# A change to a kernel

A Trainium2 kernel in raw Bass. Each change is traced through the code before it is run; then its result is given, and at the end why.

## The inputs

From the reference program:

~~~python
D_MODEL = 1024
BATCH = 1
SEQ = 256
DEPTH = 1
HEAD_DIM = 64
SWA_Q_HEADS = 8
SWA_KV_HEADS = 2
SWA_GROUP = SWA_Q_HEADS // SWA_KV_HEADS
WINDOW = 128
DIFF_HEADS = 4
DIFF_V_DIM = 2 * HEAD_DIM
SWA_WIDTH = SWA_Q_HEADS * HEAD_DIM
DIFF_WIDTH = DIFF_HEADS * DIFF_V_DIM
MIX_WIDTH = SWA_WIDTH + DIFF_WIDTH
QA_COLS = SWA_Q_HEADS * HEAD_DIM
KA_COLS = SWA_KV_HEADS * HEAD_DIM
VA_COLS = SWA_KV_HEADS * HEAD_DIM
QB_COLS = DIFF_HEADS * 2 * HEAD_DIM
KB_COLS = DIFF_HEADS * 2 * HEAD_DIM
VB_COLS = DIFF_HEADS * DIFF_V_DIM
IN_COLS = QA_COLS + KA_COLS + VA_COLS + QB_COLS + KB_COLS + VB_COLS
IN_SPLITS = (QA_COLS, QA_COLS + KA_COLS, QA_COLS + KA_COLS + VA_COLS,
             QA_COLS + KA_COLS + VA_COLS + QB_COLS,
             QA_COLS + KA_COLS + VA_COLS + QB_COLS + KB_COLS)
Q_BLOCK = 128
D_FF = 4 * D_MODEL
CONV_WIDTH = 3
EPS = 1e-6
N_HEADS_DIL = 8
N_HEADS_SB = 8
D_DIL = N_HEADS_DIL * HEAD_DIM
D_SB = N_HEADS_SB * HEAD_DIM
D_MIX = D_DIL + D_SB
def setup_inputs(seed=0):
    out = dict(first_inputs(seed))
    for name, value in second_inputs(seed + 1).items():
        if name != "x":
            out[name + "_2"] = value
    return out
def setup_inputs(seed=0):
    import zlib
    import numpy as np
    out = dict(_drawn_inputs(seed))
    spreads = {}
    factors = {'diff_lq1': 8.0,
     'conv_b': 3.266,
     'b_ada_2': 3.531,
     'g_mix_2': 8.0,
     'g_dil_out_2': 8.0,
     'g_sb_out_2': 8.0,
     'g_ffn_2': 7.718,
     'g_final_2': 2.86}
    for name, (base, spread) in spreads.items():
        noise = np.random.default_rng([zlib.crc32(name.encode()), seed]).standard_normal(out[name].shape)
        drawn = base * np.exp(spread * noise) if base else spread * noise
        out[name] = __import__('jax').numpy.asarray(drawn.astype(out[name].dtype))
    for name, factor in factors.items():
        out[name] = (out[name] * factor).astype(out[name].dtype)
    return out
~~~

## The kernel

This version passes the check below. Parts that the changes do not touch are left out, as marked.

~~~python
import math
from contextlib import ExitStack
import numpy as np
import concourse.bass as bass
from concourse import mybir
def alibi_slopes(n):
    def pow2(m):
        return [2.0 ** (-8.0 * (i + 1) / m) for i in range(m)]
    if math.log2(n).is_integer():
        return pow2(n)
    c = 2 ** int(math.floor(math.log2(n)))
    return sorted(pow2(c) + pow2(2 * c)[0::2][: n - c], reverse=True)
def two_block_kernel(nc, a, out):
# ... lines 14 to 21 left out
    P = 128
    D = a["x"].shape[2]
    S = a["x"].shape[1]
    T = S // P
    KD = D // P
    HD = 64
    HALF = 512
# ... lines 29 to 31 left out
    NEXP = a["w_gate_2"].shape[1]
    FE = a["w_gate_2"].shape[3]
    KE = FE // P
# ... lines 35 to 40 left out
    ADA_W = 1024
# ... lines 42 to 48 left out
    SWA_Q, SWA_KV, DIFF_H, DIL_H, SB_H, WINDOW = 8, 2, 4, 8, 8, 128
# ... lines 50 to 52 left out
    LANES = 3
    SLOT_N = 2 * LANES
    SLOT_W = 4096
    N_IN = 0
    IN_CHUNKS = -(-a["w_in"].shape[2] // HALF)
    N_OUT = N_IN + IN_CHUNKS
# ... lines 59 to 61 left out
    N_OUT2 = N_IN2 + IN2_CHUNKS
# ... lines 63 to 68 left out
    with ctx:
        places = {}
        def sb(name, shape, dt=f32):
# ... lines 72 to 74 left out
        def rounded_view(name, shape):
            return nc.alloc_sbuf_tensor_at(name + "_r", shape, f32r, offset=places[name])
        def sem(name):
            return ctx.enter_context(nc.semaphore(name))
        ring = sb("ring", [P, SLOT_N, SLOT_W])
        x = sb("x_tok", [P, T, D])
        hn = sb("hn", [P, T, D])
        hT = sb("hT", [P, KD, S])
        mix = sb("mix", [P, T, D])
        scratch = sb("scratch", [P, 7168])
        kT = sb("kT", [P, 8, S])
        vt = sb("v_tok", [P, T, D])
        bias = sb("bias", [P, 12, S])
        post_attn = sb("post_attn", [P, D])
        post_ffn = sb("post_ffn", [P, D])
        final_g = sb("final_g", [P, D])
        vec = sb("vec", [P, 3, P])
        ident = sb("ident", [P, P])
        from_here = sb("from_here", [P, P])
        before = sb("before", [P, P])
# ... lines 95 to 109 left out
        ms = cell(10)
# ... lines 111 to 119 stand in the diff
        nm = cell(2 * T, 8)
# ... lines 121 to 133 left out
        subc = cell(1)
# ... lines 135 to 139 left out
        PT = scratch[:, 6144:7168].rearrange("p (r n) -> p r n", r=2)
        ada = scratch[:, 0:ADA]
        halves_of_kT = kT[:, :, :].rearrange("p (b k) s -> p b (k s)", b=2)
# ... lines 143 to 151 stand in the diff
        junk = final_g[:, :]
        rows2 = kT[:, :, :].rearrange("p (t k) s -> p t (k s)", t=T)
# ... lines 154 to 171 left out
        el, el2, first = (piece(T, NEXP) for _ in range(3))
# ... lines 173 to 201 left out
        PS = [ctx.enter_context(nc.psum_tensor(f"bank{i}", [P, HALF], f32)) for i in range(8)]
        R_C, R_PRE, R_FPRE, R_MIX, R_FFN, R_SWA, R_DIL, R_SB, R_SUB = 0, 8, 16, 24, 32, 40, 44, 48, 52
# ... lines 204 to 223 left out
        s_wlo = sem("s_wlo")
# ... lines 225 to 238 stand in the diff
        s_sc = [sem("s_sc1"), sem("s_sc2")]
        s_log = [sem("s_log1"), sem("s_log2")]
# ... lines 241 to 251 left out
        s_proj = [sem("s_proj1"), sem("s_proj2")]
        s_half = sem("s_half")
        s_xsum = sem("s_xsum")
        s_sq = [sem("s_sq1"), sem("s_sq2"), sem("s_sq3")]
# ... lines 256 to 264 left out
        s_rfree = sem("s_rfree")
# ... lines 266 to 316 left out
        def split_view(lane, n=HALF):
            return [ring_r[:, place, :].rearrange("p (k n) -> p k n", n=n) for place in (LANES + lane, lane)]
        def split_part(n, part):
            lane = n % LANES
            def view(tensor, place):
                if n == N_IN + IN_CHUNKS - 1:
                    tiles = tensor[:, place, :].rearrange("p (k n) -> p k n", n=HALF)
                    return tiles[:, part * KD // 2:(part + 1) * KD // 2, 0:S]
                return tensor[:, place, part * SLOT_W // 2:(part + 1) * SLOT_W // 2]
            return view(ring, lane), view(ring_r, LANES + lane), view(ring_r, lane)
        QB0 = SWA_Q * HD + 2 * SWA_KV * HD
# ... lines 328 to 338 stand in the diff
            items2 += [(3 * part, "q", ("pair", j * P, 8 * mine + 2 * j)) for j in range(4)]
            items2 += [(3 * part + 1, "k", (j * P, 4 * mine + j)) for j in range(4)]
            items2 += [(3 * part + 2, "vt", (t, HALF * mine)) for t in range(T)]
        ITEMS = [items1, items2]
        AHEAD = [6, 10]
        def item_bank(blk, n):
# ... lines 345 to 354 stand in the diff
            if n < N_OUT:
                return s_gemm[0], 1 + max(m for m, it in enumerate(items1) if it[0] <= n - N_IN)
# ... lines 357 to 384 left out
        UNITS = [units1, units2]
# ... lines 386 to 390 left out
        def out_bank(u):
            return PS[(6 if u["kind"] == "dil" else 4) + u["t"]]
# ... lines 393 to 399 stand in the diff
        def finishes(blk):
# ... lines 401 to 404 left out
        def taken(blk, kind, where, bank):
# ... lines 406 to 412 left out
            if kind == "v":
                _, cw, c0 = where
# ... lines 415 to 420 stand in the diff
            w_in = a["w_in"].rearrange("o (k p) n -> p (o k) n", p=P)
# ... lines 422 to 429 left out
            def load(slot, src, free):
                if free is not None:
                    sp.wait_ge(*free)
                dst = ring[:, slot, :].rearrange("p (k n) -> p k n", k=src.shape[1])
                if src.shape[2] < dst.shape[2]:
                    dst = dst[:, :, 0:src.shape[2]]
                sp.dma_start(dst, src).then_inc(loaded[slot], 16)
            def straight(n, src):
                load(n % LANES, src, consumed(n - LANES) if n >= LANES else None)
            xr = a["x"].rearrange("o (t p) d -> p (o t) d", p=P)
            for t in range(T):
                sp.dma_start(x[:, t, :], xr[:, t, :]).then_inc(s_x[t], 16)
            raw = chunk_view(0)
# ... lines 443 to 452 stand in the diff
            for c in range(2):
# ... lines 454 to 475 left out
            def extra_load(m):
                src = (w_gate[:, 2, :, :], w_gate[:, 3, :, :], w_eup[:, 2, :, :])[m]
                for n, (k0, place) in enumerate(EXTRA[m]):
                    k1 = EXTRA[m][n + 1][0] if n + 1 < len(EXTRA[m]) else KD
                    sp.dma_start(place[:, 0:k1 - k0, :], src[:, k0:k1, :]).then_inc(s_extra[m], 16)
            def extra_down(e):
                for n, (k0, place) in enumerate(EXTRA_DOWN[e]):
# ... lines 483 to 489 stand in the diff
            sp.wait_ge(s_proj[1], 2 * T)
            sp.wait_ge(s_mixed, 1)
            extra_load(1)
            sp.wait_ge(s_back, 4)
# ... lines 494 to 498 left out
            sp.wait_ge(s_eg, 2)
# ... lines 500 to 529 left out
        def _(pool):
            step = [0]
            norms = [0]
            def inverse_roots(count):
                for _ in range(count):
                    first, w = ROOTS[norms[0]]
                    norms[0] += 1
                    pool.wait_ge(s_ms, norms[0])
                    pool.tensor_tensor(rstd[:, first:first + w], ms[:, first:first + w], minus_half[:, 0:w],
                                       ALU.pow).then_inc(s_rs, 1)
            def then(ins):
                step[0] += 1
                ins.then_inc(s_pool, 1)
                pool.wait_ge(s_pool, step[0])
# ... lines 544 to 569 left out
            pool.affine_select(out=bias[:, 0:SWA_Q, :], in_=bias[:, 0:SWA_Q, :], compare_op=ALU.is_ge, fill=NEG,
                               base=WINDOW - 1 - P, pattern=[[0, SWA_Q], [1, S]],
# ... lines 572 to 581 stand in the diff
                    pool.wait_ge(s_sum, 2 * (ADA_EACH * r + c) + 2)
# ... lines 583 to 590 left out
            pool.memset(tiny, 0.0).then_inc(s_bias2, 1)
# ... lines 592 to 598 stand in the diff
            pool.dma_start(wr[:, :, NGRP:NGRP + NEXP], a["w_expert_2"].rearrange("o (k p) n -> p (o k) n", p=P),
# ... lines 600 to 604 left out
# ... lines 605 to 614 stand in the diff
                pe.wait_ge(s_wlo, n + 1 + more)
            def product(dst, lhs, rhs, start, stop, **flags):
                pe.matmul(dst, lhs[0], rhs[0], start=start, stop=False, **flags)
# ... lines 618 to 624 stand in the diff
                pe.wait_ge(s_evA[blk], (n + 1) // 2)
                pe.wait_ge(s_evV[blk], n // 2)
            def project(blk, n_base, n):
                items = ITEMS[blk]
                c, kind, where = items[n]
                tag = ("attn1", "attn2")[blk]
                split_ready(n_base + c)
                bank = item_bank(blk, n)
# ... lines 633 to 636 left out
                for k in range(KD):
                    if n == 0:
                        pe.wait_ge(s_hT[tag], k + 1)
# ... lines 640 to 652 left out
            def attention(blk, n_base, fill):
# ... lines 654 to 666 left out
                for i in range(len(units) + 2):
# ... lines 668 to 682 left out
                    if i >= 2:
# ... lines 684 to 694 left out
# ... lines 695 to 712 stand in the diff
            pe.transpose(PS[7][:, 0:P], stage[:, 0, :], ident[:, :])
            pe.transpose(PS[7][:, P:2 * P], stage[:, 1, :], ident[:, :])
            pe.transpose(PS[7][:, 2 * P:2 * P + 53], stage[0:53, 2, :], ident[0:53, 0:53]).then_inc(s_vecT, 1)
            turn("attn1", hn, range(T - 1, T))
            pe.wait_ge(s_vec, 1)
            def project_first(count):
                w = split_view(N_IN % LANES)
                for half in range(2):
                    pe.wait_ge(*((s_wlo_first, 1), (s_wlo, N_IN + 1))[half])
                    for n in range(count):
                        c, kind, where = items1[n]
                        assert c == 0 and kind == "q" and n < AHEAD[0]
                        for k in range(half * KD // 2, (half + 1) * KD // 2):
                            if n == 0:
                                pe.wait_ge(s_hT["attn1"], k + 1)
                            last = product(item_bank(0, n)[:, 0:S], both(w, k, where[1], P), tiles("attn1", k),
                                           start=(k == 0), stop=(k == KD - 1))
# ... lines 730 to 732 left out
# ... lines 733 to 741 stand in the diff
            def up(i, n, more=0):
                for part in range(2):
                    split_ready(n + part, more)
                    w = split_view((n + part) % LANES)
                    for b in range(2):
                        if not isinstance(i, int):
                            pe.wait_ge(s_conv, 4 * (i - 1) + 2 * part + b + 1)
                        for f in range(2):
                            c = (2 * b + f) * P
                            for k in range(KD):
                                if isinstance(i, int) and part == b == f == 0:
                                    pe.wait_ge(s_hT["ffn"], max(k + 1, 2))
                                last = product(PS[2 * part + b][:, f * S:(f + 1) * S], both(w, k, c, P),
                                               tiles("ffn", k), start=(k == 0), stop=(k == KD - 1))
# ... lines 756 to 810 left out
            for i in range(SB_H + 2):
# ... lines 812 to 830 left out
# ... lines 831 to 838 stand in the diff
                for half, done in enumerate((s_hT["moe"], s_hTA)):
# ... lines 840 to 978 left out
        def _(sc):
            order = [0]
            def then(ins):
                order[0] += 1
                ins.then_inc(s_alink, 1)
                sc.wait_ge(s_alink, order[0])
# ... lines 985 to 989 left out
            for name, row in (("c_2", R_C), ("attn_pre_g", R_PRE), ("ffn_pre_g", R_FPRE), ("g_mix_2", R_MIX),
# ... lines 991 to 993 left out
# ... lines 994 to 1006 stand in the diff
                    split_one(n, part, more)
            def split_one(n, part, more=0):
                if n == N_IN and part == 0:
                    sc.wait_ge(s_first, 16)
                elif n == N_IN or part == 0:
                    sc.wait_ge(loaded[n % LANES], 16 * (n // LANES + 1) + 16 * more)
                raw, hi, _ = split_part(n, part)
                sc.activation(hi, raw, ACT.Copy).then_inc(s_whi, 1)
            def take(blk, pieces):
                for n in pieces:
                    if n % 2:
                        continue
                    c, kind, where = ITEMS[blk][n]
                    sc.wait_ge(s_gemm[blk], n + 1)
                    if n == 0:
                        sc.wait_ge(s_qzero, blk + 1)
                    for dst, src in taken(blk, kind, where, item_bank(blk, n)):
                        last = sc.activation(dst, src, ACT.Copy)
                    last.then_inc(s_evA[blk], 1)
            def softmaxes(blk, fill, splits):
# ... lines 1027 to 1053 left out
                for i in range(len(units) + 1):
# ... lines 1055 to 1062 left out
                        exponentials(i + 1)
# ... lines 1064 to 1069 stand in the diff
            def squares(m, t, bank_done, cleared=None, zero=None):
                if t > 0:
# ... lines 1072 to 1078 stand in the diff
            split_one(N_IN, 0)
            sc.wait_ge(s_vec, 1)
# ... lines 1081 to 1094 stand in the diff
                squares(0, t, s_proj[0], ada[:, t * (ADA // 2):(t + 1) * (ADA // 2)], zero)
            rounded("ffn", lambda k: vec[:, 2, R_FPRE + k:R_FPRE + k + 1])
            split(seq_gate(0) + 1)
            sc.activation(siluc, vec[:, 2, R_C:R_C + KD], ACT.Silu).then_inc(s_c, 1)
# ... lines 1099 to 1155 left out
            def logarithms(n):
# ... lines 1157 to 1162 left out
                sc.activation(dst, dst, ACT.Ln, bias=1.0).then_inc(s_sb1, 1)
            logarithms(0)
            for i in range(SB_H + 1):
# ... lines 1166 to 1171 left out
                take(1, BETWEEN[1].get(i, []))
# ... lines 1173 to 1179 stand in the diff
                sc.wait_ge(s_back, n + 1)
                rows = slice(n % 2 * HALF // KD, (n % 2 + 1) * HALF // KD)
                dst = hn[:, n // 2, :].rearrange("q (k p) -> q k p", k=KD)[:, :, rows]
                sc.activation(dst, PS[n][:, :].rearrange("q (p k) -> q k p", k=KD), ACT.Copy).then_inc(s_h2, 1)
# ... lines 1184 to 1223 left out
        def _(ve):
            order = [0]
            def then(ins):
                order[0] += 1
                ins.then_inc(s_link, 1)
                ve.wait_ge(s_link, order[0])
            asked, answered = [0], [0]
            def column():
                return ROOTS[asked[0]][0]
            def ask_root(ins):
                asked[0] += 1
                ins.then_inc(s_ms, 1)
            def root():
                answered[0] += 1
                ve.wait_ge(s_rs, answered[0])
                first = ROOTS[answered[0] - 1][0]
                return rstd[:, first:first + 1]
            def mean_squares(src, junk, at):
                return ve.tensor_tensor_reduce(junk, src, src, 1.0 / src.shape[1], EPS, ALU.mult, ALU.add,
                                               ms[:, at:at + 1])
            def norm(tag, t, dst):
                ask_root(mean_squares(x[:, t, :], mix[:, t, :], column()))
# ... lines 1246 to 1274 stand in the diff
                    split_one(n, part, more)
# ... lines 1276 to 1283 left out
            def take(blk, pieces):
                for n in pieces:
                    if n % 2 == 0:
                        continue
                    c, kind, where = ITEMS[blk][n]
                    ve.wait_ge(s_gemm[blk], n + 1)
                    if n == 1:
                        ve.wait_ge(s_qzero, blk + 1)
                    for dst, src in taken(blk, kind, where, item_bank(blk, n)):
                        last = ve.tensor_copy(dst, src)
                    last.then_inc(s_evV[blk], 1)
            def heads(v, t):
                return v[:, t, HALF:D].rearrange("p (h d) -> p h d", d=P)
            def softmaxes(blk, fill, splits):
# ... lines 1298 to 1343 left out
                def finish(n):
                    u = units[n]
                    r, t = row_of(u), u["t"]
                    done = list(ends.values()).index(n) + 1
# ... lines 1348 to 1357 stand in the diff
                        then(ve.tensor_tensor(den[:, r, :], den[:, r, :], esink[:, t, :], ALU.add))
                    then(ve.reciprocal(rden[:, r, :], den[:, r, :]))
                    ve.tensor_tensor(window.rearrange("p (h d) -> p h d", d=HD),
                                     out_bank(u)[:, :].rearrange("p (h d) -> p h d", d=HD),
# ... lines 1362 to 1376 stand in the diff
                        difference(i - 1)
                    if i + 1 < len(units):
# ... lines 1379 to 1384 stand in the diff
                        else:
                            finish(i - 3)
                    if i == len(units) + 1:
# ... lines 1388 to 1391 left out
                        finish(len(units) - 1)
# ... lines 1393 to 1399 stand in the diff
                    ve.wait_ge(s_sq[m], 2 * t + c + 1)
# ... lines 1401 to 1418 stand in the diff
                then(last)
                at = column()
                ask_root(ve.scalar_tensor_tensor(ms[:, at:at + 1], sq[:, 2 * t:2 * t + 1], EPS,
                                                 sq[:, 2 * t + 1:2 * t + 2], ALU.add, ALU.add))
                return root()
# ... lines 1424 to 1451 left out
            for t in range(T):
                ve.tensor_scalar(hn[:, t, :], x[:, t, :], root(), None, ALU.mult).then_inc(s_src["attn1"], 1)
# ... lines 1454 to 1456 left out
            ve.tensor_scalar(subc, vec[:, 2, R_SUB:R_SUB + 1], 1.0 - LAMBDA_INIT, None, ALU.mult).then_inc(s_vec, 1)
# ... lines 1458 to 1466 left out
            ve.wait_ge(s_sink, 16)
# ... lines 1468 to 1483 stand in the diff
                last = ve.scalar_tensor_tensor(bias[:, h, :], negdist[:, :], float(np.float32(dil_slopes[h])),
                                               lncount[:, :], ALU.mult, ALU.add)
# ... lines 1486 to 1493 stand in the diff
            split(seq_gate(0) + 1)
# ... lines 1495 to 1551 left out
            ve.wait_ge(s_mod, 1)
# ... lines 1553 to 1559 stand in the diff
            ve.scalar_tensor_tensor(gffnc, modc[:, 3, :], 1.0, vec[:, 2, R_FFN:R_FFN + KD], ALU.add, ALU.mult)\
# ... lines 1561 to 1575 left out
            for i in range(SB_H + 1):
# ... lines 1577 to 1590 left out
                if i >= 1:
                    n = i - 1
                    ve.wait_ge(s_R, n + 1)
                    dst = PT[:, n % 2, 0:384]
                    ve.tensor_tensor(dst, PS[2 + n % 2][:, 0:384], dst, ALU.add).then_inc(s_t, 1)
                take(1, BETWEEN[1].get(i, []))
                if i - 1 in SPLITS[1]:
                    split_one(*SPLITS[1][i - 1])
# ... lines 1599 to 1612 stand in the diff
# ... lines 1613 to 1759 left out
~~~

## The check

Each version is built for the chip and then run in the instruction-level simulator with its race detector on. The run must end, and the outputs must be finite and agree with the reference within bounds. A version can fail by a data race, a semaphore race, a deadlock, NaN or inf, wrong values, a read of memory that it has not written, or a refusal by the build. The simulator fills memory that was never written with NaN and refuses most reads of bytes that still belong to an earlier tile.

## Change 1, to the kernel above

~~~diff
--- before.py
+++ after.py
@@ -111,9 +111,11 @@
         rstd = cell(10)
         minus_half = cell(10)
         ROOTS = [(t, 1) for t in range(T)]
-        ROOTS += [(5 * t, 5) for t in range(T)]
+        ROOTS += [(5 * t, 1) for t in range(T)]
+        ROOTS += [(5 * t + 1, 4) for t in range(T)]
         ROOTS += [(0, 1), (1, 1)] * (2 * T)
-        ROOTS += [(2 * t, 2) for t in range(T)]
+        ROOTS += [(2 * t + 1, 1) for t in range(T)]
+        ROOTS += [(2 * t, 1) for t in range(T)]
         ROOTS += [(t, 1) for t in range(T)] * 2
         tiny = cell(1)
         sq = cell(4)
@@ -143,9 +145,10 @@
         ada_buf = [halves_of_kT[:, 0, :], halves_of_kT[:, 1, :], scratch[:, ADA:ADA + ADA_W], final_g[:, :]]
         conv = mix[:, :, :].rearrange("p c (f s) -> p c f s", s=S)
         hi_T = rounded_view("hT", [P, KD, S])
-        lo_T = {"attn1": rounded_view("hn", [P, KD, S]), "mix1": rounded_view("kT", [P, KD, S]),
-                "ffn": rounded_view("v_tok", [P, KD, S]), "mix2": rounded_view("bias", [P, KD, S])}
-        lo_T["attn2"] = lo_T["attn1"]
+        lo_T = {"attn1": rounded_view("hn", [P, KD, S]), "ffn": rounded_view("v_tok", [P, KD, S]),
+                "sb": rounded_view("bias", [P, 12, S])}
+        lo_T["swa"] = lo_T["diff"] = lo_T["attn2"] = lo_T["attn1"]
+        lo_T["dil"] = lo_T["sb"]
         act_r = lo_T["attn1"][:, :, :].rearrange("p (c f) s -> p c f s", c=2)
         ring_r = rounded_view("ring", [P, SLOT_N, SLOT_W])
         shifted = hn[:, :, :].rearrange("p t (k s) -> p (t k) s", s=S)
@@ -225,14 +228,34 @@
         s_first = sem("s_first")
         s_wlo_first = sem("s_wlo_first")
         s_adaz = sem("s_adaz")
-        s_hhi = {t: sem("s_hhi_" + t) for t in ("attn1", "mix1", "ffn", "attn2", "mix2")}
         s_shift = sem("s_shift")
         s_prod = sem("s_prod")
         s_ahi = sem("s_ahi")
-        TURNS = ["attn1", "mix1", "ffn", "attn2", "mix2", "moe"]
-        s_src = {t: sem("s_src_" + t) for t in TURNS}
-        s_turn = {t: sem("s_turn_" + t) for t in TURNS}
-        s_hT = {t: sem("s_hT_" + t) for t in TURNS}
+        HALF_K = KD // 2
+        TURN_K = {"attn1": (0, KD), "swa": (0, HALF_K), "diff": (HALF_K, KD), "ffn": (0, KD), "attn2": (0, KD),
+                  "sb": (HALF_K, KD), "dil": (0, HALF_K), "moe": (0, KD)}
+        TURN_BANKS = {"attn1": (0, 1, 2, 3), "swa": (6, 7), "diff": (2, 3), "ffn": (2, 3, 4, 5),
+                      "attn2": (0, 1, 2, 3), "sb": (4, 5), "dil": (2, 3), "moe": (2, 3, 6, 7)}
+        PROJ_BANKS = [{(0, 0): 6, (1, 0): 7, (0, 1): 0, (1, 1): 1}, {(0, 0): 4, (1, 0): 5, (0, 1): 0, (1, 1): 1}]
+        DOWN_BANKS = {(t, c): 4 + 2 * t + c for t in range(T) for c in range(2)}
+        GROUP = {t: {"swa": "mix1", "diff": "mix1", "sb": "mix2", "dil": "mix2"}.get(t, t) for t in TURN_K}
+        SECOND = ("diff", "dil")
+        TURNS = list(dict.fromkeys(GROUP.values()))
+        per_turn = lambda name: {t: named[GROUP[t]] for named in [{g: sem(name + g) for g in TURNS}] for t in TURN_K}
+        s_hhi = per_turn("s_hhi_")
+        def turned_tile(tag, k):
+            j = k - TURN_K[tag][0]
+            return PS[TURN_BANKS[tag][j // 2]][:, (j % 2) * S:(j % 2 + 1) * S]
+        def place_in_turn(tag, k):
+            return k - TURN_K[tag][0] + (HALF_K if tag in SECOND else 0)
+        def turn_count(tag, k):
+            return place_in_turn(tag, k) // 2 + 1
+        def low_tile(tag, k, n0=0, n=S):
+            row = k + HALF_K if tag == "sb" else k
+            return lo_T[tag][:, row, n0:n0 + n]
+        s_src = per_turn("s_src_")
+        s_turn = per_turn("s_turn_")
+        s_hT = per_turn("s_hT_")
         s_gemm = [sem("s_gemm1"), sem("s_gemm2")]
         s_evA = [sem("s_evA1"), sem("s_evA2")]
         s_evV = [sem("s_evV1"), sem("s_evV2")]
@@ -328,11 +351,11 @@
         KB0 = QB0 + DIFF_H * P
         items1 = [(0, "q", ("pair", j * P, 2 * j)) for j in range(4)]
         items1 += [(1, "ka", (0, 0)), (1, "v", (P, P, 0))]
-        for pair_of in range(2):
-            for h in (2 * pair_of, 2 * pair_of + 1):
-                items1.append(((QB0 + h * P) // HALF, "q", ("pair", (QB0 + h * P) % HALF, 8 + 2 * h)))
-                items1.append(((KB0 + h * P) // HALF, "k", ((KB0 + h * P) % HALF, 1 + h)))
-            items1.append((3 + pair_of, "v", (S * (1 - pair_of), S, P + S * pair_of)))
+        q_item = lambda h: ((QB0 + h * P) // HALF, "q", ("pair", (QB0 + h * P) % HALF, 8 + 2 * h))
+        k_item = lambda h: ((KB0 + h * P) // HALF, "k", ((KB0 + h * P) % HALF, 1 + h))
+        v_item = lambda pair_of: (3 + pair_of, "v", (S * (1 - pair_of), S, P + S * pair_of))
+        items1 += [q_item(0), k_item(0), q_item(1), k_item(1), q_item(2), q_item(3), v_item(0), k_item(2), k_item(3),
+                   v_item(1)]
         items2 = []
         for part in range(2):
             mine = 1 - part
@@ -345,10 +368,13 @@
             return PS[(4 + n) % 8] if n < AHEAD[blk] else PS[6 + n % 2]
         def item_waits(blk, n):
             return n - 8 if n < AHEAD[blk] else n - 2 if n >= AHEAD[blk] + 2 else None
+        FIRST_HALF = [("swa", {9: None, 10: (0, 0), 11: (1, 0), 12: (0, 1), 13: (1, 1)}),
+                      ("sb", {2: None, 4: (0, 0), 5: (1, 0), 6: (0, 1), 7: (1, 1)})]
+        PARTS_AT = [(9, 10), (2, 3)]
         BETWEEN = [{0: [6], 1: [7], 2: [8], 3: [9], 4: [10], 5: [11], 6: [12], 7: [13, 14], 8: [15]},
                    {0: [10, 11], 1: [12], 2: [13], 3: [14], 4: [15, 16], 5: [17], 6: [18], 7: [19]}]
-        SPLITS = [{1: (N_IN + 3, 0), 2: (N_IN + 3, 1), 4: (N_IN + 4, 0), 5: (N_IN + 4, 1), 8: (N_OUT, 0),
-                   9: (N_OUT, 1)},
+        SPLITS = [{1: (N_IN + 3, 0), 2: (N_IN + 3, 1), 4: (N_IN + 4, 0), 5: (N_IN + 4, 1), 7: (N_OUT, 0),
+                   8: (N_OUT, 1), 9: (N_OUT + 1, 0), 10: (N_OUT + 1, 1)},
                   {0: (N_IN2 + 4, 0), 1: (N_IN2 + 4, 1), 2: (N_IN2 + 5, 0), 3: (N_IN2 + 5, 1), 5: (N_OUT2, 0),
                    6: (N_OUT2, 1), 7: (N_OUT2 + 1, 0), 8: (N_OUT2 + 1, 1)}]
         def consumed(n):
@@ -393,7 +419,9 @@
         def needs(blk, i, values=False):
             if blk == 1:
                 return len(items2)
-            return AHEAD[0] + (5 * ((i - 3) // 3) - (0 if values else 1) if i >= 6 else 0)
+            if i < 6:
+                return AHEAD[0]
+            return (13 if values else 10) if i < 9 else (16 if values else 15)
         def turned(u):
             maps = u["maps"][0::2] if u["kind"] == "diff" else u["maps"]
             return [(i * u["w"] + kb * P, kb, m) for i, m in enumerate(maps) for kb in range(u["t"] + 1)]
@@ -415,6 +443,8 @@
                 return [(vt[:, :, c0:c0 + cw], bank[:, 0:T * cw].rearrange("p (t n) -> p t n", t=T))]
             t, c0 = where
             return [(vt[:, t, c0:c0 + HALF], bank[:, :])]
+        gain_of_mix = [lambda k: vec[:, 2, R_SWA + k:R_SWA + k + 1] if k < HALF_K else subc,
+                       lambda k: vec[:, 2, R_DIL + k:R_DIL + k + 1]]
         block = ctx.enter_context(nc.Block())
         @block.sync
         def _(sp):
@@ -443,10 +473,12 @@
             for half, done in enumerate((s_first, loaded[0])):
                 tiles_of_half = slice(half * KD // 2, (half + 1) * KD // 2)
                 sp.dma_start(raw[:, tiles_of_half, :], w_in[:, tiles_of_half, 0:HALF]).then_inc(done, 16)
+            for c in range(1, LANES):
+                straight(N_IN + c, w_in[:, :, c * HALF:(c + 1) * HALF])
             sp.dma_start(sinks, a["swa_sinks"][0].partition_broadcast(P)).then_inc(s_sink, 16)
             for n, name in enumerate(("diff_lq1", "diff_lk1", "diff_lq2", "diff_lk2")):
                 sp.dma_start(lamv[:, n, :], a[name][0].partition_broadcast(P)).then_inc(s_lamv, 16)
-            for c in range(1, IN_CHUNKS):
+            for c in range(LANES, IN_CHUNKS):
                 straight(N_IN + c, w_in[:, :, c * HALF:min((c + 1) * HALF, w_in.shape[2])])
             for c in range(2):
                 straight(N_OUT + c, w_out[:, :, c * HALF:(c + 1) * HALF])
@@ -483,7 +515,7 @@
                     k1 = EXTRA_DOWN[e][n + 1][0] if n + 1 < len(EXTRA_DOWN[e]) else KE
                     sp.dma_start(place[:, 0:k1 - k0, :], w_edown[:, 4 + e, k0:k1, :]).then_inc(s_extra[e], 16)
             expert_load(0, 0, 0, consumed(N_MOE - LANES))
-            sp.wait_ge(s_src["mix2"], T)
+            sp.wait_ge(s_src["dil"], 2 * T)
             extra_load(0)
             for c in (1, 2):
                 expert_load(0, 0, c, consumed(N_MOE - LANES + c))
@@ -572,10 +604,10 @@
                                channel_multiplier=-1).then_inc(s_mask, 1)
             pool.dma_start(post_attn[:, :], a["attn_post_g"][0].partition_broadcast(P)).then_inc(s_rows, 16)
             pool.dma_start(post_ffn[:, :], a["ffn_post_g"][0].partition_broadcast(P)).then_inc(s_rows, 16)
-            inverse_roots(3 * T)
+            inverse_roots(4 * T)
             pool.wait_ge(s_adaz, 2)
             pool.dma_start(ada[0:1, :], a["b_ada_2"]).then_inc(s_ada0, 16)
-            pool.wait_ge(s_sq[0], 2 * T)
+            pool.wait_ge(s_turn["ffn"], KD // 2)
             w_ada = a["w_ada_2"].rearrange("o (k p) n -> p (o k) n", p=P)
             with pool.Fori(0, ADA // ADA_W) as r:
                 for c in range(ADA_EACH):
@@ -592,7 +624,7 @@
             inverse_roots(2 * T)
             pool.wait_ge(s_adam, 6)
             pool.memset(qz[:, :, :], 0.0).then_inc(s_qzero, 1)
-            inverse_roots(T)
+            inverse_roots(2 * T)
             pool.wait_ge(s_mixed, 1)
             pool.dma_start(wr[:, :, 0:NGRP], a["w_group_2"].rearrange("o (k p) n -> p (o k) n", p=P),
                            allow_slow_non_contiguous=True).then_inc(s_wr, 16)
@@ -605,10 +637,10 @@
         def _(pe):
             def turn(tag, src, tiles_of_tokens=range(T)):
                 for t in tiles_of_tokens:
-                    pe.wait_ge(s_src[tag], t + 1)
-                    for k in range(KD):
-                        c = (k % 2) * S + t * P
-                        last = pe.transpose(PS[k // 2][:, c:c + P], src[:, t, k * P:(k + 1) * P], ident[:, :])
+                    pe.wait_ge(s_src[tag], t + 1 + (T if tag in SECOND else 0))
+                    for k in range(*TURN_K[tag]):
+                        last = pe.transpose(turned_tile(tag, k)[:, t * P:(t + 1) * P], src[:, t, k * P:(k + 1) * P],
+                                            ident[:, :])
                         if k % 2 and t == T - 1:
                             last.then_inc(s_turn[tag], 1)
             def split_ready(n, more=0):
@@ -618,7 +650,7 @@
                 pe.matmul(dst, lhs[0], rhs[1], start=False, stop=False, **flags)
                 return pe.matmul(dst, lhs[1], rhs[0], start=False, stop=stop, **flags)
             def tiles(tag, k, n0=0, n=S):
-                return [hi_T[:, k, n0:n0 + n], lo_T[tag][:, k, n0:n0 + n]]
+                return [hi_T[:, k, n0:n0 + n], low_tile(tag, k, n0, n)]
             def both(w, k, c0, n):
                 return [v[:, k, c0:c0 + n] for v in w]
             def piece_taken(blk, n):
@@ -695,18 +727,31 @@
                         last.then_inc(s_pv[blk], 1)
                     for n in fill.get(i, []):
                         project(blk, n_base, n)
-            def out_projection(blk, n_base):
-                tag = ("mix1", "mix2")[blk]
+                    tag, steps = FIRST_HALF[blk]
+                    if i in steps and steps[i] is None:
+                        if blk == 0:
+                            piece_taken(blk, len(items1))
+                        turn(tag, mix)
+                    elif i in steps:
+                        t, c = steps[i]
+                        if PROJ_BANKS[blk][t, c] < 2:
+                            pe.wait_ge(s_log[blk], len(units) - 1 + PROJ_BANKS[blk][t, c])
+                        out_projection(blk, tag, t, c, first=True)
+            def out_projection(blk, tag, t, c, first):
+                n = (N_OUT, N_OUT2)[blk] + c
+                split_ready(n)
+                w = split_view(n % LANES)
+                ks = range(*TURN_K[tag])
+                for j, k in enumerate(ks):
+                    pe.wait_ge(s_hT[tag], place_in_turn(tag, k) + 1)
+                    last = product(PS[PROJ_BANKS[blk][t, c]][:, :], tiles(tag, k, t * P, P), both(w, k, 0, HALF),
+                                   start=(first and j == 0), stop=(not first and k == ks[-1]), skip_group_check=True)
+                return last
+            def rest_of_projection(blk, tag):
+                turn(tag, mix)
                 for t in range(T):
                     for c in range(2):
-                        split_ready(n_base + c)
-                        w = split_view((n_base + c) % LANES)
-                        for k in range(KD):
-                            if t == 0 and c == 0:
-                                pe.wait_ge(s_hT[tag], k + 1)
-                            last = product(PS[4 + 2 * t + c][:, :], tiles(tag, k, t * P, P), both(w, k, 0, HALF),
-                                           start=(k == 0), stop=(k == KD - 1))
-                        last.then_inc(s_proj[blk], 1)
+                        out_projection(blk, tag, t, c, first=False).then_inc(s_proj[blk], 1)
             pe.wait_ge(s_const, 1)
             turn("attn1", hn, range(T - 1))
             pe.wait_ge(s_stage, 16 * 12)
@@ -733,9 +778,8 @@
             for n in range(4, AHEAD[0]):
                 project(0, N_IN, n)
             attention(0, N_IN, BETWEEN[0])
-            turn("mix1", mix)
-            out_projection(0, N_OUT)
-            turn("ffn", hn)
+            rest_of_projection(0, "diff")
+            turn("ffn", rows2)
             def zero_sums():
                 for b in range(4, 8):
                     pe.matmul(PS[b][:, :], zrow[:, 0:P], zrow[:, :], start=True, stop=False, skip_group_check=True)
@@ -831,8 +875,7 @@
                 for n in BETWEEN[1].get(i, []):
                     project(1, N_IN2, n)
             attention(1, N_IN2, {})
-            turn("mix2", mix)
-            out_projection(1, N_OUT2)
+            rest_of_projection(1, "dil")
             turn("moe", hn)
             pe.wait_ge(s_wr, 32)
             for n in range(KD // 2):
@@ -994,13 +1037,13 @@
                 sc.dma_start(stage[row:row + v.shape[0], 2, :], v).then_inc(s_stage, 16)
             def scaled(tag, scale, shift=None):
                 for k in (2, 3, 6, 7):
-                    sc.wait_ge(s_turn[tag], k // 2 + 1)
-                    sc.activation(hT[:, k, :], PS[k // 2][:, (k % 2) * S:(k % 2 + 1) * S], ACT.Identity,
+                    sc.wait_ge(s_turn[tag], turn_count(tag, k))
+                    sc.activation(hT[:, k, :], turned_tile(tag, k), ACT.Identity,
                                   scale=scale(k), bias=0.0 if shift is None else shift(k)).then_inc(s_hTA, 1)
             def rounded(tag, scale, shift=None):
-                for k in range(KD):
-                    sc.wait_ge(s_turn[tag], k // 2 + 1)
-                    sc.activation(hi_T[:, k, :], PS[k // 2][:, (k % 2) * S:(k % 2 + 1) * S], ACT.Identity,
+                for k in range(*TURN_K[tag]):
+                    sc.wait_ge(s_turn[tag], turn_count(tag, k))
+                    sc.activation(hi_T[:, k, :], turned_tile(tag, k), ACT.Identity,
                                   scale=scale(k), bias=0.0 if shift is None else shift(k)).then_inc(s_hhi[tag], 1)
             def split(n, more=0):
                 for part in range(2):
@@ -1064,6 +1107,8 @@
                     take(blk, fill.get(i, []))
                     if i in splits:
                         split_one(*splits[i])
+                    if i == PARTS_AT[blk][0]:
+                        rounded(("swa", "sb")[blk], gain_of_mix[blk])
                     for t in range(T):
                         if blk == 0 and i == min(ends[("diff", t)] + 3, len(units)):
                             head_squares(t)
@@ -1072,7 +1117,8 @@
                     sc.wait_ge(s_sq[m], 2 * t)
                 for c in range(2):
                     sc.wait_ge(bank_done, 2 * t + c + 1)
-                    sc.activation(junk[:, c * HALF:(c + 1) * HALF], PS[4 + 2 * t + c][:, :], ACT.Square,
+                    bank = (PROJ_BANKS[0], DOWN_BANKS)[m][t, c]
+                    sc.activation(junk[:, c * HALF:(c + 1) * HALF], PS[bank][:, :], ACT.Square,
                                   scale=D ** -0.5, accum_out=sq[:, 2 * t + c:2 * t + c + 1]).then_inc(s_sq[m], 1)
                     if c == 0 and cleared is not None:
                         sc.activation(cleared, zero, ACT.Copy, scale=0.0).then_inc(s_adaz, 1)
@@ -1081,14 +1127,12 @@
             rounded("attn1", lambda k: vec[:, 2, R_PRE + k:R_PRE + k + 1])
             split_one(N_IN, 1)
             split(N_IN + 1)
+            split(N_IN + 2)
             sc.wait_ge(s_lamx, 1)
             sc.activation(lam2, lam2, ACT.Exp).then_inc(s_lame, 1)
-            take(0, range(3))
-            split(N_IN + 2)
-            take(0, range(3, AHEAD[0]))
+            take(0, range(AHEAD[0]))
             softmaxes(0, BETWEEN[0], SPLITS[0])
-            split(N_OUT + 1)
-            rounded("mix1", lambda k: vec[:, 2, R_SWA + k:R_SWA + k + 1] if k < 4 else subc)
+            rounded("diff", gain_of_mix[0])
             split(N_FFN)
             zero = ident[:, P - 1:P].broadcast_to([P, ADA // 2])
             for t in range(T):
@@ -1173,7 +1217,7 @@
                 if i in SPLITS[1]:
                     split_one(*SPLITS[1][i])
             softmaxes(1, {}, {})
-            rounded("mix2", lambda k: vec[:, 2, R_DIL + k:R_DIL + k + 1])
+            rounded("dil", gain_of_mix[1])
             sc.wait_ge(s_modc, 2)
             scaled("moe", lambda k: gffnc[:, k:k + 1], lambda k: modc[:, 2, k:k + 1])
             for n in range(4):
@@ -1246,29 +1290,28 @@
                 ve.tensor_scalar(dst[:, t, :], x[:, t, :], root(), None, ALU.mult).then_inc(s_src[tag], 1)
             def scaled(tag, scale, shift=None):
                 for k in (0, 1, 4, 5):
-                    ve.wait_ge(s_turn[tag], k // 2 + 1)
-                    src = PS[k // 2][:, (k % 2) * S:(k % 2 + 1) * S]
+                    ve.wait_ge(s_turn[tag], turn_count(tag, k))
+                    src = turned_tile(tag, k)
                     if shift is None:
                         ins = ve.tensor_scalar(hT[:, k, :], src, scale(k), None, ALU.mult)
                     else:
                         ins = ve.tensor_scalar(hT[:, k, :], src, scale(k), shift(k), ALU.mult, ALU.add)
                     ins.then_inc(s_hT[tag], 1)
             def low(tag, scale, shift=None):
-                dst = lo_T[tag]
-                for k in range(KD + 1):
-                    if k < KD:
-                        ve.wait_ge(s_hhi[tag], k // 2 * 2 + 2)
-                    if k < KD:
-                        src = PS[k // 2][:, (k % 2) * S:(k % 2 + 1) * S]
+                first, end = TURN_K[tag]
+                for k in range(first, end + 1):
+                    if k < end:
+                        ve.wait_ge(s_hhi[tag], place_in_turn(tag, k) // 2 * 2 + 2)
+                        src = turned_tile(tag, k)
                         if shift is None:
-                            ve.scalar_tensor_tensor(dst[:, k, :], src, scale(k), hi_T[:, k, :],
+                            ve.scalar_tensor_tensor(low_tile(tag, k), src, scale(k), hi_T[:, k, :],
                                                     ALU.mult, ALU.subtract).then_inc(s_hT[tag], 1)
                         else:
                             ve.tensor_scalar(shifted[:, k, :], src, scale(k), shift(k), ALU.mult, ALU.add)\
                                 .then_inc(s_shift, 1)
-                    if shift is not None and k > 0:
+                    if shift is not None and k > first:
                         ve.wait_ge(s_shift, k)
-                        ve.tensor_tensor(dst[:, k - 1, :], shifted[:, k - 1, :], hi_T[:, k - 1, :], ALU.subtract)\
+                        ve.tensor_tensor(low_tile(tag, k - 1), shifted[:, k - 1, :], hi_T[:, k - 1, :], ALU.subtract)\
                             .then_inc(s_hT[tag], 1)
             def split(n, more=0):
                 for part in range(2):
@@ -1348,10 +1391,10 @@
                     window = mix[:, t, 0:HALF]
                     ve.wait_ge(s_pv[blk], n + 1)
                     if u["kind"] == "diff":
-                        ve.tensor_scalar(window, window, root(), None, ALU.mult)
+                        root()
                         ve.tensor_tensor(heads(mix, t), out_bank(u)[:, :].rearrange("p (h d) -> p h d", d=P),
                                          rstd[:, 5 * t + 1:5 * t + 5].unsqueeze(2).broadcast_to([P, DIFF_H, P]),
-                                         ALU.mult).then_inc(s_src["mix1"], 1)
+                                         ALU.mult).then_inc(s_src["diff"], 1)
                         return
                     if u["kind"] == "swa":
                         ve.wait_ge(s_ske, t + 1)
@@ -1362,15 +1405,12 @@
                                      rden[:, r, :].unsqueeze(2).broadcast_to([P, 8, HD]), ALU.mult)\
                         .then_inc(s_done[blk], 1)
                     ve.wait_ge(s_done[blk], done)
-                    if u["kind"] == "swa":
-                        mean_squares(window, junk[:, 0:HALF], 5 * t)
-                        return
-                    ask_root(mean_squares(window, junk[:, 0:HALF], 2 * t))
-                    root()
-                    for c in range(2):
-                        last = ve.tensor_scalar(mix[:, t, c * HALF:(c + 1) * HALF], mix[:, t, c * HALF:(c + 1) * HALF],
-                                                rstd[:, 2 * t + c:2 * t + c + 1], None, ALU.mult)
-                    last.then_inc(s_src["mix2"], 1)
+                    ask_root(mean_squares(window, junk[:, 0:HALF], column()))
+                    if u["kind"] == "dil":
+                        ve.tensor_scalar(window, window, root(), None, ALU.mult).then_inc(s_src["dil"], 1)
+                def scale_window(t):
+                    window = mix[:, t, 0:HALF]
+                    ve.tensor_scalar(window, window, root(), None, ALU.mult).then_inc(s_src["swa"], 1)
                 logits(0)
                 for i in range(len(units) + 2):
                     if 1 <= i <= len(units) and units[i - 1]["kind"] == "diff":
@@ -1379,6 +1419,12 @@
                         logits(i + 1)
                     if blk == 1 and i in (0, 1):
                         stick_breaking_out(i)
+                    if blk == 1 and i in (1, 2):
+                        stick_breaking_scale(i - 1)
+                    if blk == 0 and i - 4 in (ends[("swa", t)] for t in range(T)):
+                        scale_window(units[i - 4]["t"])
+                    if i == PARTS_AT[blk][1]:
+                        low(("swa", "sb")[blk], gain_of_mix[blk])
                     if i - 3 in ends.values():
                         if units[i - 3]["kind"] == "diff":
                             ask_heads(units[i - 3]["t"])
@@ -1393,7 +1439,7 @@
                     take(blk, fill.get(i, []))
                     if i - 1 in splits:
                         split_one(*splits[i - 1])
-            def post_norm(m, rows, t, read=None):
+            def post_norm(m, banks, rows, t, read=None):
                 at = column()
                 for c in range(2):
                     half = slice(c * HALF, (c + 1) * HALF)
@@ -1401,18 +1447,18 @@
                     if c == 1:
                         ask_root(ve.scalar_tensor_tensor(ms[:, at:at + 1], sq[:, 2 * t:2 * t + 1], EPS,
                                                          sq[:, 2 * t + 1:2 * t + 2], ALU.add, ALU.add))
-                    last = ve.tensor_tensor(mix[:, t, half], PS[4 + 2 * t + c][:, :], rows[:, half], ALU.mult)
+                    last = ve.tensor_tensor(mix[:, t, half], PS[banks[t, c]][:, :], rows[:, half], ALU.mult)
                 if read is None:
                     then(last)
                 else:
                     last.then_inc(read, 1)
                     ve.wait_ge(read, 1)
                 then(ve.scalar_tensor_tensor(x[:, t, :], mix[:, t, :], root(), x[:, t, :], ALU.mult, ALU.add))
-            def gated(bank, rows, t, bank_done):
+            def gated(banks, rows, t, bank_done):
                 for c in range(2):
                     half = slice(c * HALF, (c + 1) * HALF)
                     ve.wait_ge(bank_done, 2 * t + c + 1)
-                    then(ve.tensor_tensor(mix[:, t, half], PS[bank + 2 * t + c][:, :], rows[:, half], ALU.mult))
+                    then(ve.tensor_tensor(mix[:, t, half], PS[banks[t, c]][:, :], rows[:, half], ALU.mult))
                     then(ve.tensor_tensor(x[:, t, half], x[:, t, half], mix[:, t, half], ALU.add))
                     last = ve.tensor_tensor_reduce(mix[:, t, half], x[:, t, half], x[:, t, half], 1.0 / D, 0.0,
                                                    ALU.mult, ALU.add, sq[:, 2 * t + c:2 * t + c + 1])
@@ -1468,16 +1514,14 @@
             ve.tensor_scalar(negsink, sinks, -1.0, None, ALU.mult)
             ve.wait_ge(s_lame, 1)
             then(ve.tensor_scalar(lam, lam2[:, 0:1], lam2[:, 1:2], LAMBDA_INIT, ALU.subtract, ALU.add))
-            take(0, range(3))
+            take(0, range(AHEAD[0] - 2))
             split(N_IN + 2)
-            take(0, range(3, AHEAD[0] - 1))
             ve.wait_ge(s_const, 7)
             multiplicity()
-            take(0, range(AHEAD[0] - 1, AHEAD[0]))
+            take(0, range(AHEAD[0] - 2, AHEAD[0]))
             ve.wait_ge(s_mask, 1)
             softmaxes(0, BETWEEN[0], SPLITS[0])
-            low("mix1", lambda k: vec[:, 2, R_SWA + k:R_SWA + k + 1] if k < 4 else subc)
-            split(N_OUT + 1)
+            low("diff", gain_of_mix[0])
             ve.tensor_scalar(frac, iota[:, 0:NEXP], 1.0 / 64, None, ALU.mult)
             log_of_multiplicity()
             for h in range(DIL_H):
@@ -1486,8 +1530,8 @@
             then(last)
             ve.wait_ge(s_rows, 32)
             for t in range(T):
-                post_norm(0, post_attn, t)
-                norm("ffn", t, hn)
+                post_norm(0, PROJ_BANKS[0], post_attn, t)
+                norm("ffn", t, rows2)
                 if t == 0:
                     split(N_FFN)
             low("ffn", lambda k: vec[:, 2, R_FPRE + k:R_FPRE + k + 1])
@@ -1553,7 +1597,7 @@
             ve.scalar_tensor_tensor(gmixc, modc[:, 1, :], 1.0, vec[:, 2, R_MIX:R_MIX + KD], ALU.add, ALU.mult)\
                 .then_inc(s_modc, 1)
             for t in range(T):
-                post_norm(1, post_ffn, t, read=s_rfree if t == T - 1 else None)
+                post_norm(1, DOWN_BANKS, post_ffn, t, read=s_rfree if t == T - 1 else None)
                 norm("attn2", t, rows2)
             ve.wait_ge(s_modc, 1)
             ve.wait_ge(s_mod, 6)
@@ -1599,14 +1643,17 @@
             def stick_breaking_out(t):
                 ve.wait_ge(s_sbo, SB_H)
                 then(ve.tensor_copy(mix[:, t, HALF:D], PS[4 + t][:, :]))
-                then(mean_squares(mix[:, t, HALF:D], junk[:, HALF:D], 2 * t + 1))
+                ask_root(mean_squares(mix[:, t, HALF:D], junk[:, HALF:D], column()))
+            def stick_breaking_scale(t):
+                ve.tensor_scalar(mix[:, t, HALF:D], mix[:, t, HALF:D], root(), None, ALU.mult)\
+                    .then_inc(s_src["sb"], 1)
             split_one(*SPLITS[1][SB_H])
             softmaxes(1, {}, {})
             ve.memset(ranks[:, :, PASSES * NEXP:], -1.0).then_inc(s_mixed, 1)
-            low("mix2", lambda k: vec[:, 2, R_DIL + k:R_DIL + k + 1])
+            low("dil", gain_of_mix[1])
             ve.wait_ge(s_mod, 6)
             for t in range(T):
-                r = gated(4, post_attn, t, s_proj[1])
+                r = gated(PROJ_BANKS[1], post_attn, t, s_proj[1])
                 ve.tensor_scalar(hn[:, t, :], x[:, t, :], r, None, ALU.mult).then_inc(s_src["moe"], 1)
             scaled("moe", lambda k: gffnc[:, k:k + 1], lambda k: modc[:, 2, k:k + 1])
             def over_n(v, n):
~~~

### Trace

1. Hunks in order.
 - ROOTS: separate roots for the swa window, diff heads, sb and dil.
 - lo_T: the mix1 low tiles move from kT into hn; sb/dil go into bias.
 - Semaphore tables: TURN_K, TURN_BANKS, PROJ_BANKS, GROUP; s_src, s_turn, s_hT and s_hhi shared by the two halves of a mix.
 - items1 reordered; FIRST_HALF, PARTS_AT and SPLITS set; `needs` rewritten; gain_of_mix added.
 - sync: w_in chunks 1 and 2 load earlier; the extra load waits for `s_src["dil"]` at 2T.
 - Pool: root counts change; the w_ada loop waits for `s_turn["ffn"]`.
 - PE: `turn` by half; the first-half projection runs inside `attention`; `rest_of_projection` follows.
 - ScalarE: `rounded`/`scaled` by turned_tile, banks in `squares`, order of splits.
 - VectorE: `low` by half, `scale_window`, `stick_breaking_scale`, bank tables in `post_norm`/`gated`, and norm "ffn" into rows2.

2. Units of block 0. The old `needs` steps at i = 6 and 9, which fits six swa units followed by six diff units, so len(units) = 12. Swa ends at units 1 and 5, diff at 9 and 11. PE runs i = 0..13, so keys 9..13 of FIRST_HALF all occur. ScalarE runs 0..12 and VectorE 0..13, so PARTS_AT (9, 10) occurs on both.

3. Items. The new list is q0..q3, ka, v (0..5), q0, k0, q1, k1 (6..9), q2, q3, v0 (10..12), k2, k3 (13, 14), v1 (15). Units 6..8 need count 10 and values 13; units 9..11 need 15 and 16. These equal the new returns. Items 13 and 14 are projected at i = 7, item 15 at i = 8.

4. Roots. VectorE asks in the order attn1 twice, swa t = 0 (i = 4) and t = 1 (i = 8), then two head requests. Columns 0, 5, 1, 6 agree with `(5*t, 1)` and `(5*t+1, 4)`. Swa answers are consumed at i = 5 and 9, before the diff ones. In block 1, sb asks columns 1 and 3, then dil 0 and 2, as listed.

5. Can Pool stall on `s_turn["ffn"]` ≥ 4 before serving the ffn norms? From `inverse_roots(4 * T)`, eight roots cover swa 2, heads 2 and post/ffn 4 if the two attn1 roots were served earlier. The old counts (3T, 2T, T) add up only with one more pair, in left-out lines. With that pair placed early, all ffn roots precede the wait.

6. rows2 for ffn. It lies in kT, whose halves are w_ada buffers. The moved Pool wait, `pool.wait_ge(s_turn["ffn"], KD // 2)`, comes after all four pair increments of the last token tile, so the transposes have read kT before the DMA refills it. Attention's reads of kT precede s_proj on PE, and `post_norm` waits for s_sq, which follows s_proj.

7. hi_T rows 0..3 and hn as low tiles for swa: could a projection still read attn1 there? ScalarE's `rounded("swa")` waits for s_turn, incremented by transposes at PE i = 9, after item 15 at i = 8. The Trainium skill's TensorE page states that matmuls complete in program order, so those reads are over.

8. Turn of swa into banks 6 and 7. These were item banks. `piece_taken(blk, len(items1))` waits for s_evA ≥ 8 and s_evV ≥ 8, so items 14 and 15 have left. The turn itself is ordered.

9. Does PE's turn at i = 9 wait on a VectorE step that needs PE i = 10? It needs `scale_window(1)` at VectorE i = 9, which comes after `logits(10)`. A cycle exists only if PE issues unit 10's scores at i = 10. Those lines are left out, and sb has the same pattern, so no verdict is rested on it.

10. Now the first projection. Turned tiles of swa: j // 2 puts k = 0, 1 in PS[6] and k = 2, 3 in PS[7]. At PE i = 10, (t, c) = (0, 0) and PROJ_BANKS[0][0, 0] = 6, the same bank. The destination is `PS[6][:, :]`, all 512 columns, with start true at j = 0.

11. What frees PS[6]? `pe.wait_ge(s_hT[tag], place_in_turn(tag, k) + 1)` gives 1 at k = 0. `low` increments s_hT once per k: value 1 means only k = 0 has been read. The k = 1 instruction, `ve.scalar_tensor_tensor(low_tile(tag, k), src, ...)`, still has to read PS[6][:, 256:512]. The first matmul may overwrite these columns at that time.

12. Does anything else order them? ScalarE is done with both tiles, since `low` waits for s_hhi ≥ 2 before k = 0. For VectorE, `split_ready(N_OUT)` needs the split of (N_OUT, 1), issued at VectorE i = 9, before `low`. The s_log wait applies only to banks 0 and 1. The loop's other VectorE work that PE i = 10 can need, the latest of it `difference(9)`, comes before `low` at i = 10. After `low` there is only the split of (N_OUT + 1, 0), which does not complete a chunk PE waits for here. Nothing closes it. In `up`, by contrast, `max(k + 1, 2)` covers a bank of two tiles.

13. The same shape recurs for sb: turn banks 4 and 5, first projection in bank 4, wait value 1. Bank 7 at i = 11 is safe, since (0, 0) has already waited for s_hT up to 4. For diff and dil the turn banks 2 and 3 are disjoint from PROJ_BANKS.

14. ffn turned in banks 2..5: `up` writes banks 0 and 1 first, and its first k loop waits up to s_hT = 8 before part 1 reaches bank 2. The accumulation in 6, 7, 0, 1 stays open across halves with start only at j = 0, and diff's turn does not touch those banks.

15. Forecast: the Trainium skill's PSUM page says that a TensorE write and a VectorE read of one bank and quadrant together are a collision and must be guarded by a semaphore. Here PE's start on bank 6 is unordered with the k = 1 read. The race detector should report this at block 0, i = 10. The unseen score order of step 9 leaves a lesser chance of a deadlock first.

Verdict before the run: it fails with a data race (chance of passing: 10 in 100).

### Result

The version failed with a data race.

~~~text
PsumBankConflict: PSUM bank conflict (core 0): PE WRITE(bank6) and the earlier DVE READ(bank6) both use PSUM bank 6, partitions 0-31, and nothing orders them: the earlier instruction is DVE instruction #125 and engine PE is only synchronized with DVE instructions through #124.
Prior Instruction I-4504 : DVE TensorScalarPtr wait:S[s_hhi_mix1]>=2 out=[dt.float32r@hn_r_50_set+256:[[2048, 128], [1, 256]]] in=[dt.float32@bank6_set+256:[[512, 128], [1, 256]], dt.float32@vec_set+297:[[384, 128], [1, 1]], dt.float32r@hT_r_49_set+256:[[2048, 128], [1, 256]]] op0=AluOpType.mult reverse0=False op1=AluOpType.subtract reverse1=False apply_transpose=False is_tensor_scalar_addr=False is_scalar_tensor_tensor=True is_tensor_tensor_scan=False negate_second_output=False  update:S[s_hT_mix1]++1
Current Instruction I-1184 :  PE Matmult wait:S[s_hT_mix1]>=1 out=[dt.float32@bank6_set:[[512, 128], [1, 512]]] in=[dt.float32r@ring_r_53_set+20480:[[24576, 128], [1, 512]], dt.float32r@hT_r_49_set:[[2048, 128], [1, 128]]] start_tensor_calc=True stop_tensor_calc=False tile_size=(128, 128) tile_position=(0, 0) 
~~~

## Trying a fix

Steps 11 and 12 found it: PE I-1184 starts bank 6 on s_hT_mix1 >= 1, while DVE #125, I-4504, still reads bank6+256; PE has seen only #124. The first wait must be at least 2, at the shared line, which also mends sb in bank 4.

~~~diff
--- before.py
+++ after.py
@@ -744,5 +744,5 @@
                 ks = range(*TURN_K[tag])
                 for j, k in enumerate(ks):
-                    pe.wait_ge(s_hT[tag], place_in_turn(tag, k) + 1)
+                    pe.wait_ge(s_hT[tag], max(place_in_turn(tag, k) + 1, 2))
                     last = product(PS[PROJ_BANKS[blk][t, c]][:, :], tiles(tag, k, t * P, P), both(w, k, 0, HALF),
                                    start=(first and j == 0), stop=(not first and k == ks[-1]), skip_group_check=True)
~~~

The first matmul now starts after both reads of its bank by `low`, in block 0 and block 1. Later waits are unchanged, and `low` needs nothing from PE between its two increments, so no new cycle arises. The diff and dil waits already begin at 5. The remaining risk is a later fault that this stop hid, in block 1 or in the left-out handling of banks, ring slots and root counts. Chance of passing: 80 in 100.

The patched version passed the check.

The check passed, as the 80 forecast; the patched version was not run on a chip. The patch cures the fault: the same matmul now starts after both reads. It gives up only the overlap of that matmul with the k = 1 read. The shared line also covers sb in bank 4, but no run showed the fault that step 13 names there, so it stays argued from the code, and whether some other wait already orders those two rests in part on left-out lines.

## Why change 1 failed

Two engines may not use one PSUM bank and quadrant at once. The rule stands in the Trainium skill's PSUM page, and the check applies it. Before the change the tiles were turned into banks 0 to 3 and projected into `PS[4 + 2 * t + c]`, banks 4 to 7, so a wait of `k + 1` needed to cover the operand tile alone.

By that page the fault is real on a chip: an overlap raises `PSUM_COLLISION` and the read can return wrong data; the matmul could also overwrite columns not yet read.

The trace in hindsight. The forecast was right. Steps 10 to 12 decided it, and the result confirms them.

Step 5 has one false phrase, "add up only with one more pair": the old `ROOTS` holds 9T = 18 entries and the printed calls serve 6T = 12, so three pairs are unprinted. Its conclusion rests on left-out lines.

Step 2's unit ends, and step 4's loop trips built on them, are inferred, since the lines that set them are left out; step 9 left the deadlock open. That no deadlock came before this report, and that the patched version passed, settles that doubt for the simulator.

The second fault, which step 13 named for sb in bank 4, never showed in a run of its own; the patched version removes it by the same `max`.

To carry over. When a change lets a matmul write a PSUM bank that still holds turned tiles, count how many tiles share that bank and check that the wait before the first write covers the last read of all of them, not only of the operand tile it consumes.
